# A change to a kernel

A Trainium2 kernel in raw Bass. Each change is traced through the code before it is run; then its result is given, and at the end why.

## The inputs

From the reference program:

~~~python
D_MODEL = 1024
BATCH = 1
SEQ = 256
DEPTH = 2
N_A_LAYERS = DEPTH // 2
N_B_LAYERS = DEPTH - N_A_LAYERS
PLE_DIM = 256
DN_ALPHA = (2.0 * DEPTH) ** 0.25
DN_BETA = (8.0 * DEPTH) ** -0.25
NORM_EPS = 1e-5
ML_HEADS = 8
ML_QK_DIM = D_MODEL // (2 * ML_HEADS)
ML_V_DIM = D_MODEL // ML_HEADS
ML_CHUNK = 64
ML_Q_END = ML_HEADS * ML_QK_DIM
ML_K_END = 2 * ML_HEADS * ML_QK_DIM
ML_V_END = ML_K_END + ML_HEADS * ML_V_DIM
ML_I_END = ML_V_END + ML_HEADS
ML_F_END = ML_I_END + ML_HEADS
ML_IN_COLS = ML_F_END + D_MODEL
MLA_HEADS = 8
MLA_NOPE_DIM = 128
MLA_ROPE_DIM = 64
MLA_V_DIM = 128
MLA_KV_RANK = 256
MLA_Q_RANK = 384
ROPE_THETA = 10000.0
ATTN_BLOCK = 128
PEER_HEADS = 8
PEER_N_KEYS = 128
PEER_N_EXPERTS = PEER_N_KEYS * PEER_N_KEYS
PEER_KEY_DIM = 256
PEER_HALF = PEER_KEY_DIM // 2
PEER_TOPK = 16
PEER_BLOCK = 128
DEPTH_2 = 1
RET_HEADS = 4
RET_QK_DIM = 128
RET_V_DIM = 256
RET_CHUNK = 128
RET_QK_W = RET_HEADS * RET_QK_DIM
RET_V_W = RET_HEADS * RET_V_DIM
def setup_inputs(seed=0):
    out = dict(first_inputs(seed))
    for name, value in second_inputs(seed + 1).items():
        if name != "x":
            out[name + "_2"] = value
    return out
def setup_inputs(seed=0):
    import zlib
    import numpy as np
    out = dict(_drawn_inputs(seed))
    spreads = {}
    factors = {'kv_norm_g': 4.924, 'b_q_norm_g': 6.532, 'na_rel_bias_2': 8.0, 'ffn2_post_norm_2': 3.654}
    for name, (base, spread) in spreads.items():
        noise = np.random.default_rng([zlib.crc32(name.encode()), seed]).standard_normal(out[name].shape)
        drawn = base * np.exp(spread * noise) if base else spread * noise
        out[name] = __import__('jax').numpy.asarray(drawn.astype(out[name].dtype))
    for name, factor in factors.items():
        out[name] = (out[name] * factor).astype(out[name].dtype)
    return out
~~~

## The kernel

This version passes the check below. Parts that the changes do not touch are left out, as marked.

~~~python
from contextlib import ExitStack
import numpy as np
import concourse.bass as bass
from concourse import mybir
P = 128
D = 1024
T = 256
TB = T // P
KC = D // P
RING = 4
BODY = 8
F32 = mybir.dt.float32
# ... lines 13 to 18 left out
AX = mybir.AxisListType.X
ds = bass.ds
LAYERS = 2
DN_ALPHA = (2.0 * LAYERS) ** 0.25
NORM_EPS = 1e-5
RMS_EPS = 1e-6
# ... lines 25 to 32 left out
GATE_ROWS = [slice(0, H8), slice(32, 32 + H8)]
# ... lines 34 to 45 left out
RET_H = 4
# ... lines 47 to 51 left out
STREAM = (
# ... lines 53 to 56 left out
    + [("ffn1_in", 2 * FF_TILES), ("ffn1_out", FF_TILES)]
    + [("rqk", 8), ("rv", 8), ("rg", 8), ("nqk", 8), ("nv", 4), ("g_ret", 8), ("g_na", 8)]
    + [("na_out", 4), ("ret_out", 8), ("mix_out", 8)]
    + [("ffn2_in", 2 * FF_TILES), ("ffn2_out", FF_TILES)]
)
ACC_ORDER = ["a_v", "a_og", "a_out", "v0", "ple_gate0", "kv_q_down", "uq_rope", "up_v", "b_out",
             "v1", "ple_gate1", "ffn1_out", "rqk", "rv", "rg", "nv", "g_ret", "g_na",
             "na_out", "ret_out", "mix_out", "ffn2_out"]
# ... lines 65 to 70 stand in the diff
    out, at = {}, 0
    for name, n in items:
        out[name] = at
        at += n
# ... lines 75 to 108 left out
SLOT_ORDER = (
# ... lines 110 to 115 left out
    + turn("rms1") + [("ffn1", 2 * FF_TILES)] + turn("rms2") + [("nqk", 8)] + turn("rqk")
# ... lines 117 to 120 left out
SPLIT_STAGES = {"a_qk", "a_v", "a_og", "a_out", "b_out", "wq0", "u0", "v0", "ple_gate0", "kv_q_down", "wq1", "u1", "v1", "ple_gate1", "ffn1_in", "ffn1_out",
                "rqk", "rv", "rg", "nqk", "nv", "g_ret", "g_na", "na_out", "ret_out", "mix_out", "ffn2_in", "ffn2_out"}
# ... lines 123 to 125 left out
TURNED_STAGES = ("a_out", "wq0", "ple_gate0", "kv_q_down", "wq1", "ple_gate1", "ffn1_in", "rqk", "ret_out", "mix_out",
# ... lines 127 to 147 left out
def program(nc, a, out):
    with ExitStack() as ctx:
        def sbuf(name, shape, dt=F32):
            return ctx.enter_context(nc.sbuf_tensor(name, shape, dt))
        def sem(name):
            return ctx.enter_context(nc.semaphore(name))
        ps = ctx.enter_context(nc.psum_tensor("ps", [P, 8, 512], F32))
        ring = sbuf("ring", [P, RING, D])
        big_at = nc.sbuf_base
        big = sbuf("big", [P, EXPERT_TILES * T])
        X = sbuf("X", [P, TB, D])
        w_hi = sbuf("w_hi", [P, 2, D], F32R)
        w_lo = sbuf("w_lo", [P, 2, D], F32R)
        x_parts = sbuf("x_parts", [P, 2, KC, T], F32R)
        x_hi, x_lo = x_parts[:, 0], x_parts[:, 1]
        SC = sbuf("SC", [P, 4096])
        tops = sbuf("tops", [P, 1024])
        ident = sbuf("ident", [P, P])
        iota = sbuf("iota", [P, P])
        zeros = sbuf("zeros", [P, 512], BF16)
        cols = sbuf("cols", [P, 37])
        col = sbuf("col", [P, 6, 16])
# ... lines 170 to 176 stand in the diff
            names = "abcd"[:len(shape)]
            return v.rearrange(f"p ({' '.join(names)}) -> p {' '.join(names)}",
                               **{k: s for k, s in zip(names, shape)})
        def buf(at, *shape):
# ... lines 181 to 183 left out
        def acc_rows(tb):
            return ps[:, 2 * tb:2 * tb + 2, :].rearrange("p a b -> p (a b)")
        def bank(s):
            return ps[:, 4 + s % 4, :]
        rows = SC[:, 2 * 1024:4 * 1024].rearrange("p (r n) -> p r n", r=2)
# ... lines 189 to 207 left out
        halves = [SC[:, 2304 + k * T:2304 + (k + 1) * T].bitcast(U32) for k in range(2)]
# ... lines 209 to 213 left out
            return big[:, at:at + T] if isinstance(turns, int) else big[:, ds(at, T)]
        tiles_hi = sem("tiles_hi")
        tiles_low = [sem("tiles_low_dve"), sem("tiles_low_pool")]
        seconds_here = sem("seconds_here")
# ... lines 218 to 223 stand in the diff
        products_here = sem("products_here")
        first_summed = sem("first_summed")
        first_centred = sem("first_centred")
# ... lines 227 to 239 left out
        acc_full = sem("acc_full")
        acc_moved = sem("acc_moved")
        turn_ready = sem("turn_ready")
        act_step = sem("act_step")
        dve_step = sem("dve_step")
        pool_step = sem("pool_step")
        sqrt_wanted = sem("sqrt_wanted")
        sqrt_done = sem("sqrt_done")
# ... lines 248 to 253 left out
        x_rows = sem("x_rows")
# ... lines 255 to 259 left out
        eps_set = sem("eps_set")
# ... lines 261 to 302 left out
        def used(name):
            return slice(0, LATENTS if name == "kv_q_down" else D)
# ... lines 305 to 330 left out
        def acc_here(eng, name, tb=TB - 1):
            eng.wait_ge(acc_full, TB * ACC[name] + tb + 1)
        def acc_gone(eng, name):
            eng.wait_ge(acc_moved, TB * ACC[name] + TB)
        def acc_free(pe, name, tb):
            if ACC[name]:
                pe.wait_ge(acc_moved, TB * (ACC[name] - 1) + tb + 1)
        def head_rows(h):
            return slice(64 * (h % 2), 64 * (h % 2) + 64)
# ... lines 340 to 345 left out
            def wait(self):
                self.eng.wait_ge(self.sem, self.n)
# ... lines 348 to 351 left out
        ml_sig = buf(3 * BK, TB, D)
        ml_raw = buf(4 * BK, TB, H8, 129)
        ml_hn = buf(6 * BK, TB, D)
# ... lines 355 to 362 left out
        ple_sig = buf(3 * BK, TB, D)
        ple_side = buf(4 * BK, TB, D)
# ... lines 365 to 368 left out
        mla_v = buf(3 * BK, TB, D)
# ... lines 370 to 384 left out
        sq_junk = buf(10 * BK, D)
# ... lines 386 to 392 left out
        post_tmp = buf(7 * BK, TB, D)
        rqk = buf(0, TB, 2 * RET_H, 2, 64)
        rqk_rot = buf(BK, TB, 2 * RET_H, 2, 64)
        rqkT = buf(2 * BK, 2 * RET_H, T)
        ret_v = buf(3 * BK, TB, D)
        ret_g = buf(4 * BK, TB, D)
# ... lines 399 to 405 left out
        sig_ret = buf(9 * BK, TB, D)
        sig_na = buf(10 * BK, TB, D)
# ... lines 408 to 418 left out
        merged = buf(0, TB, D)
        merged_tmp = buf(BK, TB, D)
# ... lines 421 to 426 left out
        def _(sp):
            def load(name, w, j):
                i = TILE[name] + j
                if i >= RING:
                    before = TILE_NAMES[i - RING]
                    if before in SPLIT_STAGES:
                        low_here(sp, SPLIT[before] + i - RING - TILE[before])
                    else:
                        sp.wait_ge(tiles_begun, i - RING + 2)
                sp.dma_start(tile(i)[:, 0:w.shape[2]], w[j]).then_inc(tile_landed[i % RING], 16)
            def stream(name, w):
                n, j = w.shape[0], 0
                if n >= 3 * BODY:
# ... lines 440 to 442 left out
                    with sp.Fori(1, looped // BODY, 1) as turns:
                        for j in range(BODY):
                            i = TILE[name] + j
                            low_here(sp, SPLIT[name] + BODY + j - RING, turns - 1)
                            sp.dma_start(tile(i), w[ds(turns * BODY + j, 1), :, :].rearrange("a p n -> p (a n)")
                                         ).then_inc(tile_landed[i % RING], 16)
                    j = looped
                for j in range(j, n):
                    load(name, w, j)
            for name, _ in STREAM:
                stream(name, a[name])
# ... lines 454 to 460 stand in the diff
        def _(pool):
            step = Steps(pool, pool_step)
            nc.gpsimd.memset(zeros[:], 0.0).then_inc(zeros_set, 1)
# ... lines 464 to 469 stand in the diff
                if wait:
                    pool.wait_ge(*wait)
                for r in range(ROW_SETS[k]):
                    pool.dma_start(rows[:, r, :], a[f"rows{k}"][r:r + 1, :].to_broadcast([P, D])).then_inc(rows_in, 16)
# ... lines 474 to 488 left out
            def scale_first(name):
                n = LN_TURNS.index(name)
                pool.wait_ge(rows_in, 16 * sum(ROW_SETS[:n + 1]))
                for f in range(2):
                    at = slice(512 * f, 512 * f + 512)
                    pool.wait_ge(first_centred, 2 * n + f + 1)
                    nc.gpsimd.tensor_tensor(X[:, 0, at], X[:, 0, at], rows[:, 0, at], ALU.mult
                                            ).then_inc(first_scaled, 1)
            def sum_first(name, total, addend):
                n = SUM_TURNS.index(name)
                pool.wait_ge(products_here, 3 * n + 1)
                for f in range(2):
                    at = slice(512 * f, 512 * f + 512)
# ... lines 502 to 505 left out
            for layer in range(LAYERS):
# ... lines 507 to 514 left out
                if not layer:
                    sum_first("x1", X, ple_sig)
# ... lines 517 to 522 left out
            for dst, name in ((ret_cos, "ret_cos"), (ret_sin, "ret_sin"), (na_colmask, "na_colmask"),
                              (ret_logit, "ret_logit"), (ret_up, "ret_up"), (ret_down, "ret_down")):
                src = a[name] if name != "ret_logit" else a[name].to_broadcast([P, 2 * RET_H])
                pool.dma_start(dst, src).then_inc(mix_in, 16)
            take_low(pool, "rqk", 0)
# ... lines 528 to 530 left out
            take_low(pool, "mix_out", 0)
# ... lines 532 to 535 left out
        def _(pe):
            def begins_tile(mm):
                mm.then_inc(tiles_begun, 1)
            def to_acc(name, lhs, n, width=D, here=None):
                halves = [(f, min(512, width - 512 * f)) for f in range((width + 511) // 512)]
                for k in range(n):
# ... lines 542 to 545 left out
                    for tb in range(TB):
                        if k == 0:
                            acc_free(pe, name, tb)
                        for f, cnt in halves:
# ... lines 550 to 559 left out
            def x_hi_of(turn, q):
                pe.wait_ge(x_hi_ready, 4 * PART_TURNS.index(turn) + q + 2)
# ... lines 562 to 611 left out
            def split_wide(name, j, xs, k, first, last, turns=0, width=D, per_tile=1, blocks=None):
                halves = [(f, min(512, width - 512 * f)) for f in range((width + 511) // 512)]
# ... lines 614 to 920 left out
            for q in range(3):
                s = SLOT["rope"] + q
                slot_free(pe, s)
                for c in range(2 if q < 2 else 0):
                    for tb in range(TB):
                        src = q_rot[:, tb].rearrange("p a b c -> p (a b c)")[:, (2 * q + c) * P:(2 * q + c + 1) * P]
                        mm = nc.tensor.transpose(bank(s)[:, (2 * c + tb) * P:(2 * c + tb + 1) * P], src, ident[:])
                for tb in range(TB if q == 2 else 0):
                    src = rope_k2[:, tb].rearrange("p a b c -> p (a b c)")
# ... lines 930 to 1000 left out
            split_to_acc("rqk", turn="rms2")
# ... lines 1002 to 1005 left out
            turn_over("rqk", rqk_rot.rearrange("p t h a b -> p t (h a b)"))
# ... lines 1007 to 1073 left out
            split_to_acc("mix_out", turn="merged")
# ... lines 1075 to 1077 left out
        def _(act):
# ... lines 1079 to 1081 left out
            def sqrt_table():
                S.activation(spare[:], ident[:, 0:1], ACT.Sqrt)
            def square_roots(n, at=0):
                sqrts[0] += 1
                act.wait_ge(sqrt_wanted, sqrts[0])
                S.activation(col[:, 1, at:at + n], col[:, 0, at:at + n], ACT.Sqrt).then_inc(sqrt_done, 1)
            def sigmoid_table():
                S.activation(spare[:], ident[:, 0:1], ACT.Sigmoid)
            def rms_root(src, at):
                step.wait()
                step(S.activation(sq_junk, src, ACT.Square, accum_out=col[:, 2, at:at + 1]))
                step.wait()
                S.activation(col[:, 1, at:at + 1], col[:, 2, at:at + 1], ACT.Sqrt, scale=1.0 / D, bias=eps[:, 0:1]
                             ).then_inc(sqrt_done, 1)
            def block_root(tb):
                sqrts[0] += 1
                act.wait_ge(sqrt_wanted, sqrts[0])
                S.activation(col[:, 1, tb:tb + 1], mv[:, tb, 1:2], ACT.Sqrt, bias=eps[:, 1:2]).then_inc(sqrt_done, 1)
            def block_diag(name, tb):
                act.wait_ge(inverse_ready, TB * LN_TURNS.index(name) + tb + 1)
                S.mul(diag[:, tb], ident[:], col[:, 1, tb:tb + 1]).then_inc(diag_ready, 1)
            def roots_by_block(name, following):
                n = LN_TURNS.index(name)
                block_root(0)
                act.wait_ge(mean_ready, n + 1)
                for f in range(2):
                    at = slice(512 * f, 512 * f + 512)
                    S.activation(X[:, 0, at], X[:, 0, at], ACT.Identity, bias=col[:, 2, 0:1]).then_inc(first_centred, 1)
                block_diag(name, 0)
                take_high(act, following, 0)
# ... lines 1112 to 1137 left out
            def highs(name, first, last, following=None):
                for j in range(first, last):
                    take_high(act, name, j)
                if following:
                    take_high(act, following, 0)
            def split_from_slots(name, dst, n, first=1, following=None):
                for j in range(first, n + 2):
                    if j < n:
                        take_high(act, name, j)
                    elif j == n and following:
                        take_high(act, following, 0)
# ... lines 1149 to 1155 left out
            def highs_and_seconds(name, n, following=None):
                for j in range(1, n + 2):
                    if j < n:
                        take_high(act, name, j)
                    elif j == n and following:
                        take_high(act, following, 0)
# ... lines 1162 to 1168 left out
            def from_acc(name, dst, func, width=D):
                for tb in range(TB):
                    acc_here(act, name, tb)
                    S.activation(dst(tb), acc_rows(tb)[:, 0:width], func).then_inc(acc_moved, 1)
# ... lines 1173 to 1178 left out
            def log_sigmoid_part(dst, src, tmp):
                step(S.activation(tmp, src, ACT.Abs))
                step.wait()
                step(S.activation(tmp, tmp, ACT.Exp, scale=-1.0))
                step.wait()
                return S.activation(dst, tmp, ACT.Ln, bias=1.0)
# ... lines 1185 to 1189 left out
            split_from_slots("a_qk", ml_qk, 8, first=2, following="a_v")
            act.dma_start(X[:], a["x"]).then_inc(x_in, 16)
            highs("a_v", 1, 4)
            act.wait_ge(gates_scanned, 1)
            S.activation(ml_rows[0:H8, 9, :], ml_rows[0:H8, 8, :], ACT.Exp, scale=-1.0).then_inc(floor_ready, 1)
            highs("a_v", 4, 8, following="a_og")
            for tb in range(TB):
                acc_here(act, "a_v", tb)
                S.copy(ml_v[:, tb, :, 0:P], acc_rows(tb).rearrange("p (h n) -> p h n", h=H8)).then_inc(acc_moved, 1)
            act.wait_ge(gate_cols_ready, 1)
            def ml_decay(h):
# ... lines 1201 to 1204 left out
                step(S.activation(ml_w[:, h % 2, 0:T], bank(s)[:, 0:T], ACT.Exp, scale=-1.0,
                                  bias=gate_cols[:, 0, h:h + 1]))
                step.wait()
                ins = S.activation(ml_w[:, h % 2, T:T + P], bank(s)[:, T:T + P], ACT.Exp, scale=-1.0,
                                   bias=gate_cols[:, 1, h:h + 1])
# ... lines 1210 to 1219 left out
                free(S.copy(ml_raw[:, :, h, :], bank(s).rearrange("p (t n) -> p t n", t=TB)[:, :, 0:129]), s)
            from_acc("a_og", lambda tb: ml_sig[:, tb, :], ACT.Sigmoid)
            act.wait_ge(consts_in, 16 * CONST_LOADS)
            sqrt_table()
# ... lines 1224 to 1230 stand in the diff
                highs_and_seconds(f"wq{layer}", 16)
                highs(f"u{layer}", 0, 2)
                for half in range(2):
                    for tb in range(TB):
                        for g in range(2):
                            s = SLOT[f"scores{layer}"] + 4 * half + 2 * tb + g
                            slot_here(act, s)
                            at = tb * 2048 + (8 * half + 4 * g) * P
# ... lines 1239 to 1249 left out
                def experts_with_gates(j):
# ... lines 1251 to 1256 left out
                    if done:
# ... lines 1258 to 1262 left out
                        act.sem_inc(gelu_ready, 1)
                def keep_gates(n):
                    s = group_slot(layer, n)
                    slot_here(act, s)
                    tiles = slice(after(n) + 1, EXPERT_TILES)
# ... lines 1268 to 1329 left out
                for tb in range(TB):
                    acc_here(act, f"ple_gate{layer}", tb)
                    S.activation(acc_rows(tb), acc_rows(tb), ACT.Sigmoid).then_inc(sigmoids_here, 1)
# ... lines 1333 to 1335 left out
            act.wait_ge(first_summed, 2 * SUM_TURNS.index("x1") + 2)
# ... lines 1337 to 1340 left out
            highs("kv_q_down", 1, 6)
            act.wait_ge(angles_ready, 1)
            S.activation(sincos.rearrange("p a b c -> p (a b c)"), angle.rearrange("p a b c -> p (a b c)"),
                         ACT.Sin).then_inc(sines_ready, 1)
# ... lines 1345 to 1351 stand in the diff
                    step.wait()
                    step(S.activation(sq_junk[:, 0:hi - lo], latent[:, tb, lo:hi], ACT.Square, scale=(hi - lo) ** -0.5,
                                      accum_out=col[:, 2, 2 * tb + k:2 * tb + k + 1]))
                step.wait()
                S.activation(col[:, 1, 2 * tb:2 * tb + 2], col[:, 2, 2 * tb:2 * tb + 2], ACT.Sqrt, bias=eps[:, 1:2]
                             ).then_inc(sqrt_done, 1)
# ... lines 1358 to 1366 left out
            for tb in range(TB):
                acc_here(act, "uq_rope", tb)
                ins = S.copy(q_rope[:, tb].rearrange("p a h c -> p h a c"),
                             acc_rows(tb)[:, 0:512].rearrange("p (h a c) -> p h a c", h=H8, a=2))
                ins.then_inc(acc_moved, 1)
# ... lines 1372 to 1381 left out
            def exponents(name, n, h, dst, parts, scale):
                act.wait_ge(maxima_ready, n + h + 1)
                for tb, (lo, hi) in enumerate(parts):
                    src = bank(SLOT[(name, "scores", h)]) if name == "mla" else na_s[:, h % 2]
                    step(S.activation(dst[:, h % 2, lo:hi], src[:, lo:hi], ACT.Exp, scale=scale,
                                      bias=col[:, 2 + h % 2, 8 + tb:9 + tb],
                                      accum_out=col[:, 4 + h % 2, tb:tb + 1]))
                step.wait()
                act.sem_inc(exps_ready, 1)
# ... lines 1391 to 1429 left out
                highs(f"ffn{n}_out", 1, 4)
                sqrt_table()
                highs(f"ffn{n}_out", 4, FF_TILES)
            def pre_norm(ready):
# ... lines 1434 to 1452 stand in the diff
            log_sigmoid_part(ret_lg[:, 1, :], ret_logit, ret_lg[:, 0, :]).then_inc(logits_ready, 1)
            highs("rqk", 4, 8, following="rv")
            from_acc("rqk", lambda tb: rqk[:, tb].rearrange("p h a b -> p (h a b)"), ACT.Copy)
            highs("rv", 1, 8, following="rg")
            from_acc("rv", lambda tb: ret_v[:, tb, :], ACT.Copy)
            highs("rg", 1, 8, following="nqk")
            from_acc("rg", lambda tb: ret_g[:, tb, :], ACT.Silu)
            highs_and_seconds("nqk", 8, following="nv")
            turned("rqk", rqkT)
# ... lines 1462 to 1467 left out
            highs("nv", 3, 4, following="g_ret")
# ... lines 1469 to 1484 left out
            for h in range(RET_H):
# ... lines 1486 to 1496 left out
                for tb in range(TB):
                    step.wait()
                    step(S.activation(ret_junk, bank(s)[:, tb * T:(tb + 1) * T], ACT.Square,
                                      accum_out=col[:, 3, RET_H * tb + h:RET_H * tb + h + 1]))
                step.wait()
                act.sem_inc(slot_moved[s % 4], 1)
            act.sem_inc(sums_ready, 1)
# ... lines 1504 to 1508 left out
            highs("ret_out", 1, 8, following="mix_out")
            turned_parts("merged")
            highs("mix_out", 1, 4)
# ... lines 1512 to 1521 stand in the diff
            counts = {"sqrt": 0, "rows": 0, "sums": 0}
            V = nc.vector
            def tt(out, x, y, op):
# ... lines 1525 to 1530 left out
            def wait():
                step.wait()
            def by_halves(op):
                for f in range(2):
                    for tb in range(TB):
                        op(tb, slice(512 * f, 512 * f + 512))
                    wait()
                    dve.sem_inc(turn_ready, 1)
            def inverse_roots(n, wanted=True):
                if wanted:
                    wait()
                    dve.sem_inc(sqrt_wanted, 1)
                counts["sqrt"] += 1
                dve.wait_ge(sqrt_done, counts["sqrt"])
                step(V.reciprocal(col[:, 1, 0:n], col[:, 1, 0:n]))
# ... lines 1546 to 1562 left out
            def low_parts(name, first, last, gain=None):
                for q in range(first, last):
                    s = SLOT[f"turn_{name}"] + q
                    dve.wait_ge(x_hi_ready, 4 * PART_TURNS.index(name) + q + 2)
                    if gain is None:
                        c = slice(2 * q, 2 * q + 2)
# ... lines 1569 to 1577 left out
            def lows(name, first, last, following=None):
                for j in range(first, last):
                    take_low(dve, name, j)
                if following:
                    take_low(dve, following, 0)
# ... lines 1583 to 1593 left out
            def rows_here():
                counts["rows"] += 1
                dve.wait_ge(rows_in, 16 * sum(ROW_SETS[:counts["rows"]]))
            def acc_moved_up_to(name, tb):
                dve.wait_ge(acc_moved, TB * ACC[name] + tb + 1)
            def reciprocal_root(at):
                counts["sqrt"] += 1
                dve.wait_ge(sqrt_done, counts["sqrt"])
                step(V.reciprocal(col[:, 1, at:at + 1], col[:, 1, at:at + 1]))
                wait()
            def root_of(tb, at):
                reciprocal_root(at)
                V.tensor_scalar(diag[:, tb], ident[:], col[:, 1, at:at + 1], None, ALU.mult).then_inc(diag_ready, 1)
            def inverse_of(at):
                counts["sqrt"] += 1
                dve.wait_ge(sqrt_done, counts["sqrt"])
                V.reciprocal(col[:, 1, at:at + 1], col[:, 1, at:at + 1]).then_inc(inverse_ready, 1)
            def layer_norm(name, turn):
                for tb, total in enumerate((X[:, 0, :], acc_rows(1))):
                    acc_here(dve, name, tb)
                    ins = V.scalar_tensor_tensor(out=total, in0=X[:, tb, :], scalar=DN_ALPHA, in1=acc_rows(tb),
                                                 op0=ALU.mult, op1=ALU.add)
                    if tb == 0:
                        ins.then_inc(acc_moved, 1)
# ... lines 1618 to 1627 left out
                    dve.sem_inc(sqrt_wanted, 1)
                    if tb == 0:
                        V.tensor_scalar(col[:, 2, 0:1], mv[:, 0, 0:1], -1.0, None, ALU.mult).then_inc(mean_ready, 1)
                rows_here()
                for f in range(2):
                    at = slice(512 * f, 512 * f + 512)
                    V.scalar_tensor_tensor(out=X[:, 1, at], in0=total[:, at], scalar=mv[:, 1, 0:1],
                                           in1=rows[:, 0, at], op0=ALU.subtract, op1=ALU.mult).then_inc(turn_ready, 1)
# ... lines 1636 to 1638 left out
                dve.sem_inc(acc_moved, 1)
            def products(name, here, dst, factor):
                n = SUM_TURNS.index(name)
                for tb, parts in enumerate(((0, D), (0, 512, D))):
                    here(tb)
                    for lo, hi in zip(parts, parts[1:]):
                        V.tensor_tensor(dst[:, tb, lo:hi], acc_rows(tb)[:, lo:hi], factor[:, tb, lo:hi], ALU.mult
                                        ).then_inc(products_here, 1)
                    dve.wait_ge(products_here, 3 * n + 1 + 2 * tb)
                    dve.sem_inc(acc_moved, 1)
            def scaled_rows(turn, tb):
                slot_here(dve, SLOT[f"turn_{turn}"] + 3)
                stt(X[:, tb, :], X[:, tb, :], col[:, 1, tb:tb + 1], rows[:, 1, :], ALU.mult, ALU.add)
                wait()
                if tb == TB - 1:
                    dve.sem_inc(rows_used, 1)
# ... lines 1655 to 1659 left out
            def mean_square_roots(n, width, eps, src=2):
                counts["sums"] += 1
                dve.wait_ge(sums_ready, counts["sums"])
                ts(col[:, 0, 0:n], col[:, src, 0:n], 1.0 / width, eps, ALU.mult, ALU.add)
                inverse_roots(n)
# ... lines 1665 to 1684 stand in the diff
            V.tensor_tensor(x_lo[:], XT, x_hi[:], ALU.subtract).then_inc(xt_split, 1)
            lows("a_qk", 0, 2)
            s = SLOT["gates"]
            slot_here(dve, s)
# ... lines 1689 to 1694 left out
            dve.sem_inc(slot_moved[s % 4], 1)
            dve.sem_inc(gates_split, 1)
# ... lines 1697 to 1712 left out
            dve.sem_inc(gates_scanned, 1)
            lows("a_qk", 7, 8)
            lows("a_v", 0, 8, following="a_og")
# ... lines 1716 to 1719 left out
            dve.sem_inc(slot_moved[s % 4], 1)
            dve.sem_inc(gate_cols_ready, 1)
# ... lines 1722 to 1746 left out
            c16 = lambda k: col[:, k, 0:16].rearrange("p (t h) -> p t h", t=TB)
# ... lines 1748 to 1751 left out
            step(V.reciprocal(col[:, 2, :], col[:, 3, :]))
            wait()
            tt(col[:, 3, :], col[:, 2, :], col[:, 2, :], ALU.mult)
            wait()
            tt(col[:, 4, :], col[:, 3, :], mv[:, :, 1], ALU.mult)
            wait()
            ts(col[:, 0, :], col[:, 4, :], NORM_EPS, None, ALU.add)
            inverse_roots(16)
            tt(col[:, 5, :], col[:, 1, :], col[:, 2, :], ALU.mult)
            wait()
            acc_gone(dve, "a_og")
            def gated_heads(tb, features):
                for h in range(features.start // P, features.stop // P):
                    k = H8 * tb + h
                    at = ml_hn[:, tb, h * P:(h + 1) * P]
                    stt(at, at, col[:, 5, k:k + 1], ml_sig[:, tb, h * P:(h + 1) * P], ALU.mult, ALU.mult)
# ... lines 1768 to 1785 left out
            def routing(layer):
# ... lines 1787 to 1802 left out
                top = col[:, 2, 0:16]
# ... lines 1804 to 1806 left out
                step(V.tensor_scalar(halves[0], fi, 4, None, ALU.logical_shift_right))
                step(V.tensor_scalar(halves[1], fi, 15, None, ALU.bitwise_and))
                wait()
                tt(fv, fv, top[:, :, None].to_broadcast([P, 16, TOPK]), ALU.subtract)
                for k in range(2):
                    step(V.tensor_copy(HL[:, k].rearrange("p t h k -> p (t h k)"), halves[k]))
                wait()
                dve.sem_inc(softmax_wanted, 1)
# ... lines 1815 to 1825 left out
            def gates_from_exps(layer):
                fv = FV.rearrange("p t h k -> p (t h) k")
                dve.wait_ge(softmax_exps, layer + 1)
                step(V.tensor_reduce(col[:, 2, 0:16], fv, AX, ALU.add))
                wait()
                step(V.reciprocal(col[:, 3, 0:16], col[:, 2, 0:16]))
# ... lines 1832 to 1834 left out
                dve.sem_inc(routes_ready, 1)
            def peer(layer):
# ... lines 1837 to 1913 left out
                else:
                    for tb in range(TB):
# ... lines 1916 to 1918 left out
                        dve.sem_inc(acc_moved, 1)
                        V.tensor_tensor(X[:, tb, :], X[:, tb, :], ple_sig[:, tb, :], ALU.add).then_inc(turn_ready, 1)
# ... lines 1921 to 1923 left out
            tt(X[:, 1, :], X[:, 1, :], ple_sig[:, 1, :], ALU.add)
# ... lines 1925 to 1949 left out
            dve.sem_inc(angles_ready, 1)
# ... lines 1951 to 1966 left out
            def latents_of(tb):
                acc_here(dve, "kv_q_down", tb)
                V.tensor_copy(latent[:, tb, :], acc_rows(tb)[:, 0:LATENTS]).then_inc(latents_here, 1)
                dve.wait_ge(latents_here, tb + 1)
                dve.sem_inc(acc_moved, 1)
            def latent_roots(tb):
                counts["sqrt"] += 1
                dve.wait_ge(sqrt_done, counts["sqrt"])
                at = slice(2 * tb, 2 * tb + 2)
                step(V.reciprocal(col[:, 1, at], col[:, 1, at]))
                wait()
                for k in (1, 0):
                    step(V.tensor_scalar(latent_diag[:, tb, k], ident[:], col[:, 1, 2 * tb + k:2 * tb + k + 1], None,
                                         ALU.mult))
                wait()
                dve.sem_inc(latents_ready, 1)
# ... lines 1983 to 1999 left out
            dve.sem_inc(rope_ready, 1)
            def maxima(h, src, parts, scale):
                for tb, (lo, hi) in enumerate(parts):
                    step(V.tensor_reduce(col[:, 2 + h % 2, 10 + tb:11 + tb], src[:, lo:hi], AX, ALU.max))
                wait()
                ts(col[:, 2 + h % 2, 8:10], col[:, 2 + h % 2, 10:12], -scale, None, ALU.mult)
                wait()
                dve.sem_inc(maxima_ready, 1)
            def normalise(n, h, p, parts):
                dve.wait_ge(exps_ready, n + h + 1)
                step(V.reciprocal(col[:, 4 + h % 2, 2:4], col[:, 4 + h % 2, 0:2]))
                wait()
                for tb, (lo, hi) in enumerate(parts):
                    ts(p[:, h % 2, lo:hi], p[:, h % 2, lo:hi], col[:, 4 + h % 2, 2 + tb:3 + tb], None, ALU.mult)
                wait()
                dve.sem_inc(probs_ready, 1)
# ... lines 2016 to 2022 left out
            def mla_probs(h):
                normalise(0, h, mla_p, parts)
                dve.sem_inc(slot_moved[SLOT[("mla", "scores", h)] % 4], 1)
# ... lines 2026 to 2040 left out
            def ffn(n):
                base, looped = SLOT[f"ffn{n}"], 2 * FF_TILES // BODY
                def product(j, turns=0):
                    at = slice(j, j + 1) if isinstance(turns, int) else ds(turns * 4 + j, 1)
# ... lines 2045 to 2065 left out
                        pair(j, turns - 1)
                for j in range(4 * looped, FF_TILES):
                    pair(j)
                lows(f"ffn{n}_out", 1, FF_TILES)
# ... lines 2070 to 2076 stand in the diff
            dve.wait_ge(mix_in, 16 * 6)
            dve.wait_ge(logits_ready, 1)
            ts(ret_lg[:, 2, :], ret_logit, 0.0, None, ALU.min)
            dve.wait_ge(na_bias_in, 64)
            for tb in range(TB):
                v = na_bias[:, tb].rearrange("p h r c -> p (h r) c")
                tt(v, v, na_colmask[:, None, :].to_broadcast([P, 32, 64]), ALU.add)
                lows("rqk", 5 + 2 * tb, min(7 + 2 * tb, 8))
# ... lines 2085 to 2087 left out
            acc_gone(dve, "rqk")
            for tb in range(TB):
                bc = lambda v: v[:, None, :].to_broadcast([P, 2 * RET_H, 64])
                rotate(rqk_rot[:, tb, :, 0, :], rqk_rot[:, tb, :, 1, :], rqk[:, tb, :, 0, :], rqk[:, tb, :, 1, :],
# ... lines 2092 to 2095 left out
            dve.sem_inc(turn_ready, 2)
# ... lines 2097 to 2099 left out
            turned("rqk", rqkT)
            lows("nv", 1, 2)
            nparts = ((0, T), (T, 2 * T))
            def na_max(h):
# ... lines 2104 to 2111 left out
                dve.sem_inc(slot_moved[s % 4], 1)
# ... lines 2113 to 2119 left out
            lows("nv", 2, 4, following="g_ret")
# ... lines 2121 to 2129 left out
            def ret_exponent(h):
# ... lines 2131 to 2135 left out
                dve.sem_inc(decay_wanted, 1)
            ret_exponent(0)
            for h in range(RET_H):
# ... lines 2139 to 2148 left out
                dve.sem_inc(slot_moved[s % 4], 1)
# ... lines 2150 to 2156 left out
            mean_square_roots(2 * RET_H, T, RMS_EPS, src=3)
            acc_gone(dve, "rg")
            def gated_retention(tb, features):
                if tb == 0 and features.start:
                    take_low(dve, "na_out", 3)
                for h in range(features.start // T, features.stop // T):
                    k = RET_H * tb + h
                    stt(ret_y[:, tb, h, :], ret_y[:, tb, h, :], col[:, 1, k:k + 1],
# ... lines 2165 to 2167 left out
            acc_here(dve, "na_out", 0)
            V.tensor_tensor(merged[:, 0, :], sig_na[:, 0, :], acc_rows(0), ALU.mult).then_inc(acc_moved, 1)
            low_parts("ret", 0, 1)
            acc_here(dve, "na_out", 1)
            V.tensor_tensor(merged[:, 1, :], sig_na[:, 1, :], acc_rows(1), ALU.mult).then_inc(acc_moved, 1)
            low_parts("ret", 1, 4)
            lows("ret_out", 1, 8)
# ... lines 2175 to 2185 stand in the diff
def wide(w):
    return np.ascontiguousarray(w.reshape(-1, P, w.shape[1]))
def by_feature(v):
# ... lines 2189 to 2216 left out
def layout(i):
    w, wmix = i["a_w_in"][0], i["w_mix_in_2"][0]
    gate_w = np.zeros((D, GATE_WIDTH), w.dtype)
    for g, at in enumerate(GATE_ROWS):
        gate_w[:, at] = w[:, 2048 + g * H8:2048 + (g + 1) * H8]
    kv_up, uq = i["kv_w_up"].reshape(KV_RANK, H8, 2 * P), i["b_w_uq"][0].reshape(Q_RANK, H8, P + ROPE)
    at = np.clip(np.arange(64)[None, :] - np.arange(64)[:, None] + 15, 0, 30)
    m = {
# ... lines 2225 to 2234 left out
        "up_k": wide(kv_up[:, :, 0:P].reshape(KV_RANK, D)), "up_v": wide(kv_up[:, :, P:].reshape(KV_RANK, D)),
        "uq_nope": wide(uq[:, :, 0:P].reshape(Q_RANK, D)), "uq_rope": wide(uq[:, :, P:].reshape(Q_RANK, 512)),
        "b_out": wide(i["b_w_out"][0]),
        "rqk": wide(wmix[:, 0:1024]), "rv": wide(wmix[:, 1024:2048]), "rg": wide(wmix[:, 2048:3072]),
        "nqk": tall(wmix[:, 3072:4096]),
        "nv": np.ascontiguousarray(wmix[:, 4096:4608].reshape(4, 2, P, 512).transpose(0, 2, 1, 3)).reshape(4, P, D),
        "g_ret": wide(wmix[:, 4608:5632]), "g_na": wide(wmix[:, 5632:6656]),
        "ret_out": wide(i["w_ret_out_2"][0]), "na_out": wide(i["w_na_out_2"][0]),
        "mix_out": wide(i["w_mix_out_2"][0]),
# ... lines 2244 to 2246 left out
    for n in (1, 2):
        t = tall(i[f"ffn{n}_w_in_2"][0])
        m[f"ffn{n}_in"] = np.stack([t[:FF_TILES], t[FF_TILES:]], axis=1).reshape(2 * FF_TILES, P, D)
        m[f"ffn{n}_out"] = wide(i[f"ffn{n}_w_out_2"][0])
    for l in range(LAYERS):
        m[f"p{l}"] = by_feature(i["p"][l, 0])
        m[f"wq{l}"] = tall(i["peer_w_q"][l])
        m[f"keys{l}"] = np.ascontiguousarray(
            i["peer_sub_keys"][l].reshape(2, KC, P, P).transpose(0, 3, 1, 2)).reshape(2, P, D)
        m[f"u{l}"] = np.ascontiguousarray(
            i["peer_u"][l].reshape(EXPERT_TILES, P, KC, P).transpose(0, 3, 2, 1)).reshape(EXPERT_TILES, P, D)
        m[f"v{l}"] = i["peer_v"][l].reshape(EXPERT_TILES, P, D)
        m[f"ple_proj{l}"] = wide(i["ple_w_proj"][l])
        m[f"ple_gate{l}"] = wide(i["ple_w_gate"][l])
    rows = [(i["ln_g"][l, k], i["ln_b"][l, k]) for l in range(LAYERS) for k in range(2)]
    rows += [(i[n][0],) for n in ("ffn1_post_norm_2", "mix_post_norm_2", "ffn2_post_norm_2")]
    for k, r in enumerate(rows):
        m[f"rows{k}"] = np.stack(r)
    return m
def kernel(**inputs):
# ... lines 2267 to 2272 left out
    out = nc.dram_tensor("out", (1, T, D), F32, kind="ExternalOutput").ap()
# ... lines 2274 to 2276 left out
~~~

## The check

Each version is built for the chip and then run in the instruction-level simulator with its race detector on. The run must end, and the outputs must be finite and agree with the reference within bounds. A version can fail by a data race, a semaphore race, a deadlock, NaN or inf, wrong values, a read of memory that it has not written, or a refusal by the build. The simulator fills memory that was never written with NaN and refuses most reads of bytes that still belong to an earlier tile. The race detector takes semaphore waits and drains, with what follows from them, as order. Queue order serves between TensorE's matmuls and transposes, except in the row-tile case below; on another engine it does not order a compute instruction's write after an earlier compute instruction's read, whatever the distance. It also counts as data races, when nothing orders them, two engines on one PSUM bank and 32-partition quadrant, reads included; two matmuls from different row tiles of one tiling mode into one bank and quadrant; and two Pool instructions in which different Q7 cores both read or both write the same 16 partitions, the cores being counted from each operand's start partition. A wait on an engine's compute instruction covers its earlier compute instructions. Most reads of SBUF or PSUM bytes last written under another tensor's name are refused, padding included.

## Change 1, to the kernel above

~~~diff
--- before.py
+++ after.py
@@ -65,6 +65,7 @@
 TURN_ORDER = ["ml_out", "ln0_0", "ln0_1", "ln1_0", "ln1_1", "x2", "rqk", "ret"]
 LN_TURNS = ["ln0_0", "ln0_1", "ln1_0", "ln1_1"]
 SUM_TURNS = ["x1", "merged"]
+POST_NORMS = ["ffn1_out", "mix_out", "ffn2_out"]
 DIAG_TURNS = LN_TURNS + ["rms1", "rms2", "rms3"]
 PAIRED = {"a_out", "v0", "ple_gate0", "v1", "ple_gate1", "ffn1_out", "ret_out", "mix_out", "ffn2_out"}
 def starts(items):
@@ -170,7 +171,7 @@
         stats = sbuf("stats", [P, 16, 6])
         mv = sbuf("mv", [P, 16, 2])
         spare = sbuf("spare", [P, 1])
-        eps = sbuf("eps", [P, 2])
+        eps = sbuf("eps", [P, 3])
         def shaped(v, *shape):
             if len(shape) == 1:
                 return v
@@ -218,6 +219,8 @@
         gates_activated = sem("gates_activated")
         gelus_done = sem("gelus_done")
         diag_ready = sem("diag_ready")
+        post_products = sem("post_products")
+        post_squares = sem("post_squares")
         mean_ready = sem("mean_ready")
         inverse_ready = sem("inverse_ready")
         sigmoids_here = sem("sigmoids_here")
@@ -454,7 +457,7 @@
             for tb in range(TB):
                 for f in range(2):
                     at = slice(512 * f, 512 * f + 512)
-                    sp.wait_ge(x_rows, 2 * TB + 2 * tb + f + 1)
+                    sp.wait_ge(x_rows, 4 * TB + 2 * tb + f + 1)
                     sp.dma_start(out[:, tb, at], X[:, tb, at]).then_inc(stored, 16)
             sp.wait_ge(stored, 32 * TB)
         @block.gpsimd
@@ -464,6 +467,7 @@
             nc.gpsimd.memset(ml_v[:, :, :, 128:129], 1.0).then_inc(ones_set, 1)
             nc.gpsimd.memset(eps[:, 0:1], RMS_EPS).then_inc(eps_set, 1)
             nc.gpsimd.memset(eps[:, 1:2], NORM_EPS).then_inc(eps_set, 1)
+            nc.gpsimd.memset(eps[:, 2:3], 4.0 * RMS_EPS).then_inc(eps_set, 1)
             def load_rows(k, wait=None):
                 if k:
                     pool.wait_ge(rows_used, k)
@@ -1224,7 +1228,7 @@
             square_roots(16)
             turned_parts("ml_out", GAIN_ML)
             highs("a_out", 1, 8)
-            act.wait_ge(eps_set, 2)
+            act.wait_ge(eps_set, 3)
             roots_by_block("ln0_0", "wq0")
             def peer(layer):
                 turned_parts(f"ln{layer}_0")
@@ -1345,7 +1349,7 @@
             highs("kv_q_down", 6, 7)
             sqrt_table()
             highs("kv_q_down", 7, 8)
-            act.wait_ge(eps_set, 2)
+            act.wait_ge(eps_set, 3)
             for tb in range(TB):
                 act.wait_ge(latents_here, tb + 1)
                 for k, (lo, hi) in enumerate(((0, KV_RANK), (KV_RANK + ROPE, LATENTS))):
@@ -1434,19 +1438,31 @@
                 for tb in range(TB):
                     act.wait_ge(*ready(tb))
                     rms_root(X[:, tb, :], TB + tb)
-            def post_norm(name, following=None):
+            def post_norm(name, following=None, half=False):
+                scale, bias = (4.0 / D, eps[:, 2:3]) if half else (1.0 / D, eps[:, 0:1])
                 for tb in range(TB):
                     acc_here(act, name, tb)
-                    rms_root(acc_rows(tb), tb)
+                    n = TB * POST_NORMS.index(name) + tb
+                    for f in range(2):
+                        if f:
+                            act.wait_ge(post_products, 2 * n + 1)
+                        at = slice(512 * f, 512 * f + 512)
+                        S.activation(sq_junk[:, at], acc_rows(tb)[:, at], ACT.Square,
+                                     accum_out=col[:, 2 + f, tb:tb + 1]).then_inc(post_squares, 1)
+                    act.wait_ge(post_squares, 2 * n + 2)
+                    step(S.activation(col[:, 4, tb:tb + 1], col[:, 3, tb:tb + 1], ACT.Identity, scale=scale, bias=bias))
+                    step.wait()
+                    S.activation(col[:, 1, tb:tb + 1], col[:, 2, tb:tb + 1], ACT.Sqrt, scale=scale,
+                                 bias=col[:, 4, tb:tb + 1]).then_inc(sqrt_done, 1)
                     if tb == 0 and following:
                         take_high(act, following, 0)
             sqrt_table()
-            act.wait_ge(eps_set, 2)
+            act.wait_ge(eps_set, 3)
             pre_norm(lambda tb: (turn_ready, 2 * TURN["x2"] + tb + 1))
             turned_parts("rms1", GAIN_FFN1)
             ffn(1)
-            post_norm("ffn1_out", "rqk")
-            pre_norm(lambda tb: (x_rows, tb + 1))
+            post_norm("ffn1_out", "rqk", half=True)
+            pre_norm(lambda tb: (x_rows, 2 * tb + 2))
             turned_parts("rms2", GAIN_MIX)
             act.wait_ge(mix_in, 16 * 6)
             highs("rqk", 1, 4)
@@ -1512,10 +1528,10 @@
             sqrt_table()
             highs("mix_out", 4, 8)
             post_norm("mix_out", "ffn2_in")
-            pre_norm(lambda tb: (x_rows, TB + tb + 1))
+            pre_norm(lambda tb: (x_rows, 2 * TB + 2 * tb + 2))
             turned_parts("rms3", GAIN_FFN2)
             ffn(2)
-            post_norm("ffn2_out")
+            post_norm("ffn2_out", half=True)
         @block.vector
         def _(dve):
             step = Steps(dve, dve_step)
@@ -1665,20 +1681,25 @@
             def pre_norm():
                 for tb in range(TB):
                     root_of(tb, TB + tb)
-            def post_norm(name, weight, halves=False):
+            def post_norm(name):
                 for tb in range(TB):
-                    reciprocal_root(tb)
                     if tb == 0:
                         rows_here()
-                    for f in range(2 if halves else 1):
-                        at = slice(512 * f, 512 * f + 512) if halves else slice(0, D)
-                        step(V.scalar_tensor_tensor(out=post_tmp[:, tb, at], in0=acc_rows(tb)[:, at],
-                                                    scalar=col[:, 1, tb:tb + 1], in1=rows[:, 0, at],
-                                                    op0=ALU.mult, op1=ALU.mult))
-                        wait()
-                        V.scalar_tensor_tensor(out=X[:, tb, at], in0=post_tmp[:, tb, at], scalar=weight,
+                    acc_here(dve, name, tb)
+                    n = TB * POST_NORMS.index(name) + tb
+                    for f in (1, 0):
+                        at = slice(512 * f, 512 * f + 512)
+                        if f == 0:
+                            dve.wait_ge(post_squares, 2 * n + 1)
+                        V.tensor_tensor(post_tmp[:, tb, at], acc_rows(tb)[:, at], rows[:, 0, at], ALU.mult
+                                        ).then_inc(post_products, 1)
+                    dve.wait_ge(post_products, 2 * n + 2)
+                    reciprocal_root(tb)
+                    dve.sem_inc(acc_moved, 1)
+                    for f in range(2):
+                        at = slice(512 * f, 512 * f + 512)
+                        V.scalar_tensor_tensor(out=X[:, tb, at], in0=post_tmp[:, tb, at], scalar=col[:, 1, tb:tb + 1],
                                                in1=X[:, tb, at], op0=ALU.mult, op1=ALU.add).then_inc(x_rows, 1)
-                    dve.sem_inc(acc_moved, 1)
                 dve.sem_inc(rows_used, 1)
             dve.wait_ge(gate_w_in, 48)
             dve.wait_ge(x_hi_ready, 1)
@@ -2070,7 +2091,7 @@
             pre_norm()
             turned_parts("rms1", GAIN_FFN1)
             ffn(1)
-            post_norm("ffn1_out", 0.5)
+            post_norm("ffn1_out")
             pre_norm()
             turned_parts("rms2", GAIN_MIX)
             lows("rqk", 1, 5)
@@ -2175,11 +2196,11 @@
             products("merged", lambda tb: acc_here(dve, "ret_out", tb), merged_tmp, sig_ret)
             turned_parts("merged")
             lows("mix_out", 1, 8)
-            post_norm("mix_out", 1.0)
+            post_norm("mix_out")
             pre_norm()
             turned_parts("rms3", GAIN_FFN2)
             ffn(2)
-            post_norm("ffn2_out", 0.5, True)
+            post_norm("ffn2_out")
 def tall(w):
     n = w.shape[1] // P
     return np.ascontiguousarray(w.reshape(KC, P, n, P).transpose(2, 1, 0, 3)).reshape(n, P, D)
~~~

### Trace

1. The diff, hunk by hunk.
- `POST_NORMS`: new list, indices 0, 1, 2.
- `eps`: [P, 2] to [P, 3].
- New semaphores `post_products`, `post_squares`.
- SP store: `x_rows` threshold `4 * TB + 2 * tb + f + 1`.
- Pool: third memset, `eps[:, 2:3]`, third `eps_set` increment.
- Three `act.wait_ge(eps_set, 3)`.
- ACT `post_norm`: two Squares per row block (banks 2tb, 2tb+1), `sq_junk`, `col[:, 1..4, tb]`; `pre_norm` thresholds on `x_rows`.
- DVE `post_norm`: products into `post_tmp`, `acc_moved` earlier, two `x_rows` increments per tb; `weight` dropped at three calls.

2. `x_rows`. Each call now adds 4: ffn1_out 1..4, mix_out 5..8, ffn2_out 9..12. The first ACT `pre_norm` on `x_rows` waits 2, 4; the second waits `2*2 + 2*tb + 2` = 6, 8; SP waits 8 + 1..4 = 9..12, in the order tb, f in which DVE increments. The old counts (2, 2, 4; SP at 5..8) agree with no other incrementer. Every threshold names the intended instruction.

3. `eps`. Pool writes all three columns under the name `eps` and increments to 3; ACT waits 3 before the first use. `eps[:, 2:3]` starts at byte 8 in fp32, aligned. SBUF grows by 4 bytes a partition; no total can be formed. Two more semaphores against the 256 on the core, of which some are reserved.

4. PSUM banks. The Trainium skill, "PSUM — Partial Sum Buffer", states that two engines on one bank and quadrant collide, reads included. n = 0 (ffn1_out, tb 0): ACT reads bank 0 (`post_squares` 1) while DVE reads bank 1 (`post_products` 1). ACT's f = 1 waits `post_products >= 1`, then reads bank 1; DVE's f = 0 waits `post_squares >= 1`, then reads bank 0. n = 1: banks 2, 3, thresholds 3 and 3. n = 5: thresholds 11 and 11, banks 2, 3. The first access of each engine waits on nothing from the other within the block, so no cycle forms, and each bank is handed over by a wait on the reading instruction.

5. Is `acc_moved` raised after ACT's reads too? DVE runs `dve.wait_ge(post_products, 2 * n + 2)`, then `reciprocal_root(tb)`, which waits `sqrt_done` from the Sqrt; ACT issued that after `act.wait_ge(post_squares, 2 * n + 2)`. Both Squares and both products precede the increment. One increment per tb, as before.

6. Values. With S0, S1 the half sums: `col4 = scale*S1 + bias`, `col1 = sqrt(scale*S0 + col4)`. For `half`: sqrt(4(S/D + eps)) = 2·rms, reciprocal 0.5/rms, the old weight 0.5. Otherwise 1/rms. `X += (acc*rows) * col1` equals the old expression. `half=True` is set for ffn1_out and ffn2_out, matching 0.5, 1.0, 0.5. Each product has one PSUM input, which is legal; Identity with a pointer bias is already used in `roots_by_block`. `sqrt_done` still gains one per tb.

7. Same-engine chains on ACT in `col`. Squares write `col[:, 2, tb]`, `col[:, 3, tb]`; the wait at 2n+2 precedes Identity's read; `step.wait()` precedes Sqrt's reads of `col[:, 4, tb]` and `col[:, 2, tb]`. New users `col[:, 3, tb]`, `col[:, 4, tb]`: earlier users (among them `exponents`, `normalise`, the retention sums read by `mean_square_roots`) feed the matmuls behind `acc_here`, so `acc_full` orders them. Between post_norms, the earlier reads are covered by `step.wait()` in the `pre_norm` roots. `col[:, 1, tb]` is rewritten by the next Sqrt only after ACT's `x_rows` waits, which cover DVE's reads.

8. `sq_junk`. The replaced `rms_root` began with `step.wait()` and waited for its Square. The new Squares have no opening `step.wait()`. Who wrote `sq_junk` before? For tb 0: `rms_root` in `pre_norm`, whose Square was followed by `step.wait()`. For tb 1: tb 0's Squares on the same columns, covered by `act.wait_ge(post_squares, 2 * n + 2)` with n = 0, value 2. The following `rms_root` writes all of `sq_junk` after the wait at value 4. `sq_junk = buf(10 * BK, D)` shares bytes with `sig_na`, whose DVE reads precede `merged` and so `mix_out`'s `acc_full`. The two halves are disjoint, so f = 0 and f = 1 do not clash.

9. `post_tmp = buf(7 * BK, TB, D)`. The write formerly followed `reciprocal_root(tb)`, hence `acc_full` through ACT; it now follows `acc_here(dve, name, tb)` directly. The loss is the order after ACT's Square, Sqrt and everything ACT issued earlier. Which ACT accesses touch 7·BK of `big` stands in lines left out. PE reads of `big` by the accumulation itself: `post_tmp[:, 0]` is written after `acc_full` for tb 0 only, the same value ACT waited on in the old chain, so the order against PE is unchanged. ACT's second Square-dependent wait, `post_squares >= 2n+1`, covers earlier ACT work from f = 0 on; only the f = 1 product of tb 0 lacks it, and ACT's preceding printed work is `highs` into `w_hi` and `sqrt_table`. The read of `post_tmp` follows the wait at 2n+2. Reuse by the next call follows the DVE reads through `x_rows`, `pre_norm` and `acc_full`.

10. `rows`. `rows_here()` now comes first, before the root. Pool's `load_rows` waits `rows_used >= k` and an optional wait whose arguments are left out; `rows` lies in `SC`, and nothing printed ties that wait to the post-norm root. `dve.sem_inc(rows_used, 1)` is a sequencer increment: are the reads of `rows` complete? Only the products read `rows`, and `dve.wait_ge(post_products, 2 * n + 2)` for tb 1 precedes the increment. Ordered.

11. `X`. The update of `X[:, tb, at]` reads and writes disjoint halves per instruction, after `wait()` in `reciprocal_root`. ACT's earlier reads of `X` in `rms_root` precede `sqrt_done`; PE's reads precede `acc_full`.

12. Semaphore races. `post_squares` is incremented by ACT only, `post_products` by DVE only, each in program order, so each threshold has one meeting instruction. Can ACT run ahead? Its increment 2n+2 needs product 2n+1, and DVE waits 2n+1 on a counter that only rises. The increment on a Square with `accum_out` is attached as `step(...)` appears to attach it elsewhere; the body of `Steps` is partly left out. `take_high(act, following, 0)` after tb 0 keeps its place; DVE's tb 1 needs `post_squares` 3, issued after it, just as the old `sqrt_done` was, so no new cycle arises.

13. Weighing. Counts, values and bank handovers all close on printed lines. The riskiest new access is the pair of ACT and DVE reads of `acc_rows(tb)`, closed by `act.wait_ge(post_products, 2 * n + 1)` and `dve.wait_ge(post_squares, 2 * n + 1)`. The open remainder is the earlier first write to `post_tmp`, whose other users are not printed. The version is expected to pass.

Verdict before the run: it passes the check (chance of passing: 85 in 100).

### Result

The version passed the check.

## Why change 1 passed

A near version failed with a data race:

~~~text
PsumBankConflict: PSUM bank conflict (core 0): Activation READ(ps) and the earlier DVE READ(ps) both use PSUM bank 0, partitions 0-31, and nothing orders them: the earlier instruction is DVE instruction #2493 and engine Activation is only synchronized with DVE instructions through #2492.
Prior Instruction I-23634 : DVE TensorTensor wait:S[acc_full]>=23 out=[dt.float32@big_set+14336:[[32768, 128], [1, 1024]]] in=[dt.float32@ps_set:[[4096, 128], [1, 1024]], dt.float32@SC_set+2048:[[4096, 128], [1, 1024]]] op=AluOpType.mult  update:S[dve_step]++1
[cut]
~~~

From that version to this one:

~~~diff
--- before.py
+++ after.py
@@ -66,4 +66,5 @@
 LN_TURNS = ["ln0_0", "ln0_1", "ln1_0", "ln1_1"]
 SUM_TURNS = ["x1", "merged"]
+POST_NORMS = ["ffn1_out", "mix_out", "ffn2_out"]
 DIAG_TURNS = LN_TURNS + ["rms1", "rms2", "rms3"]
 PAIRED = {"a_out", "v0", "ple_gate0", "v1", "ple_gate1", "ffn1_out", "ret_out", "mix_out", "ffn2_out"}
@@ -219,4 +220,6 @@
         gelus_done = sem("gelus_done")
         diag_ready = sem("diag_ready")
+        post_products = sem("post_products")
+        post_squares = sem("post_squares")
         mean_ready = sem("mean_ready")
         inverse_ready = sem("inverse_ready")
@@ -1089,10 +1092,10 @@
             def sigmoid_table():
                 S.activation(spare[:], ident[:, 0:1], ACT.Sigmoid)
-            def rms_root(src, at, half=False):
+            def rms_root(src, at):
                 step.wait()
                 step(S.activation(sq_junk, src, ACT.Square, accum_out=col[:, 2, at:at + 1]))
                 step.wait()
-                S.activation(col[:, 1, at:at + 1], col[:, 2, at:at + 1], ACT.Sqrt, scale=(4.0 if half else 1.0) / D,
-                             bias=eps[:, 2:3] if half else eps[:, 0:1]).then_inc(sqrt_done, 1)
+                S.activation(col[:, 1, at:at + 1], col[:, 2, at:at + 1], ACT.Sqrt, scale=1.0 / D, bias=eps[:, 0:1]
+                             ).then_inc(sqrt_done, 1)
             def block_root(tb):
                 sqrts[0] += 1
@@ -1437,7 +1440,19 @@
                     rms_root(X[:, tb, :], TB + tb)
             def post_norm(name, following=None, half=False):
+                scale, bias = (4.0 / D, eps[:, 2:3]) if half else (1.0 / D, eps[:, 0:1])
                 for tb in range(TB):
                     acc_here(act, name, tb)
-                    rms_root(acc_rows(tb), tb, half)
+                    n = TB * POST_NORMS.index(name) + tb
+                    for f in range(2):
+                        if f:
+                            act.wait_ge(post_products, 2 * n + 1)
+                        at = slice(512 * f, 512 * f + 512)
+                        S.activation(sq_junk[:, at], acc_rows(tb)[:, at], ACT.Square,
+                                     accum_out=col[:, 2 + f, tb:tb + 1]).then_inc(post_squares, 1)
+                    act.wait_ge(post_squares, 2 * n + 2)
+                    step(S.activation(col[:, 4, tb:tb + 1], col[:, 3, tb:tb + 1], ACT.Identity, scale=scale, bias=bias))
+                    step.wait()
+                    S.activation(col[:, 1, tb:tb + 1], col[:, 2, tb:tb + 1], ACT.Sqrt, scale=scale,
+                                 bias=col[:, 4, tb:tb + 1]).then_inc(sqrt_done, 1)
                     if tb == 0 and following:
                         take_high(act, following, 0)
@@ -1672,5 +1687,12 @@
                         rows_here()
                     acc_here(dve, name, tb)
-                    step(V.tensor_tensor(post_tmp[:, tb, :], acc_rows(tb), rows[:, 0, :], ALU.mult))
+                    n = TB * POST_NORMS.index(name) + tb
+                    for f in (1, 0):
+                        at = slice(512 * f, 512 * f + 512)
+                        if f == 0:
+                            dve.wait_ge(post_squares, 2 * n + 1)
+                        V.tensor_tensor(post_tmp[:, tb, at], acc_rows(tb)[:, at], rows[:, 0, at], ALU.mult
+                                        ).then_inc(post_products, 1)
+                    dve.wait_ge(post_products, 2 * n + 2)
                     reciprocal_root(tb)
                     dve.sem_inc(acc_moved, 1)
~~~

The change has ACT and DVE both read `acc_rows(tb)`, banks `2 * tb` and `2 * tb + 1`. In the passing kernel DVE's read came after `reciprocal_root(tb)`, hence after ACT's Square.

The near version moved the product ahead of `reciprocal_root(tb)` and kept both reads whole, each behind `acc_full`, with no wait on the other engine's read. The message names DVE's TensorTensor of 1024 columns at `acc_full>=23`, which is `TB * 11 + 0 + 1`: `ffn1_out`, `tb` 0, bank 0. The Activation read is cut from the message; it is likely the Square in `rms_root(acc_rows(tb), tb, half)`.

The rule is stated by the message and by the Trainium skill, "PSUM — Partial Sum Buffer": two engines on one bank and quadrant at once raise a collision error, reads against reads included.

This version gives each engine one bank at a time. ACT runs `f` 0 then 1; DVE runs `for f in (1, 0)`. `act.wait_ge(post_products, 2 * n + 1)` holds ACT off the odd bank until DVE's read has completed, and `dve.wait_ge(post_squares, 2 * n + 1)` holds DVE off the even bank. Thresholds run 1, 3, up to 11 at `n` 5. Neither first read waits on the other engine, so no cycle forms. A run on the chip: not run.

The trace in hindsight. The forecast was right. Step 4 decided it: both bank handovers, thresholds 1, 3 and 11, are the waits that the near version lacked. Steps 2, 5 and 6 recount correctly. Step 9 misnames one wait: `post_squares >= 2n+1` is DVE's wait on ACT's first Square of the block, `dve.wait_ge(post_squares, 2 * n + 1)`, not a wait of ACT, whose own wait is at `2 * n + 2`; the order that step 9 draws from it holds. 

Step 9 rested on left-out lines for the other users of `7 * BK`, step 10 on the unprinted `load_rows` wait arguments, step 12 on the partly printed `Steps`, and step 7 on unprinted matmul chains behind `acc_full`. The pass settles these doubts for the simulator's race detector only: the earlier `post_tmp` write and the earlier `rows_here()` raised no race.

To carry over. When a change lets ScalarE and VectorE read the same PSUM accumulator after one shared wait on the matmul, map each read to its bank and check that semaphore waits or drains, with what follows from them, hand each bank over, such as a wait on the other engine's reading instruction or on a later compute instruction of that engine; two reads collide as a read and a write do.
